# A change to a kernel

A Trainium2 kernel in raw Bass. Each change is traced through the code before it is run; then its result is given, and at the end why.

## The inputs

From the reference program:

~~~python
D_MODEL = 1024
BATCH = 1
SEQ = 1024
DEPTH = 2
DEC_BATCH = 8
DEC_SEQ = 16
PAST_LEN = 512
CHUNK = 64
N_MIXERS = 2
N_HGRN_LAYERS = (DEPTH + 1) // 2
N_GLA_LAYERS = DEPTH // 2
HGRN_EXPAND = 128
HGRN_HEADS = D_MODEL // HGRN_EXPAND
HGRN_DK = HGRN_EXPAND
HGRN_DV = D_MODEL // HGRN_HEADS
HGRN_FDIM = HGRN_HEADS * HGRN_DK
GLA_HEADS = 4
GLA_KEY_DIM = D_MODEL // 2
GLA_VAL_DIM = D_MODEL
GLA_DK = GLA_KEY_DIM // GLA_HEADS
GLA_DV = GLA_VAL_DIM // GLA_HEADS
GLA_GATE_RANK = 16
GLA_GATE_NORMALIZER = 16.0
D_FF = 2816
CONV_WIDTH = 3
ALPHA = (2.0 * DEPTH) ** 0.25
BETA = (8.0 * DEPTH) ** -0.25
LN_EPS = 1e-5
RMS_EPS = 1e-6
kernel_name = "hgrn2_gla_convffn_streaming_step"
~~~

The reference program's inputs, by name, type and shape:

~~~text
x_prompt: float32 [1, 1024, 1024]
x_sample: float32 [8, 16, 1024]
state_hgrn: float32 [1, 8, 8, 128, 128]
state_gla: float32 [1, 8, 4, 128, 256]
state_ffn_conv: float32 [2, 8, 2, 2816]
lb_param: float32 [3, 1024]
hgrn_w_in: float32 [1, 1024, 4096]
hgrn_w_out: float32 [1, 1024, 1024]
hgrn_norm_g: float32 [1, 128]
gla_w_in: float32 [1, 1024, 3088]
gla_w_gk2: float32 [1, 16, 512]
gla_b_gk2: float32 [1, 512]
gla_w_out: float32 [1, 1024, 1024]
gla_norm_g: float32 [1, 256]
ln_mix_g: float32 [2, 1024]
ln_mix_b: float32 [2, 1024]
ffn_w_up: float32 [2, 1024, 5632]
ffn_conv_w: float32 [2, 3, 2816]
ffn_conv_b: float32 [2, 2816]
ffn_w_down: float32 [2, 2816, 1024]
ln_ffn_g: float32 [2, 1024]
ln_ffn_b: float32 [2, 1024]
~~~

## The kernel

This version passes the check below. Parts that the changes do not touch are left out, as marked.

~~~python
import concourse.bass as bass
from concourse import mybir
from contextlib import ExitStack
P = 128
D = 1024
KD = D // P
PROMPT, STREAMS, STREAM_T = 1024, 8, 16
T = PROMPT + STREAMS * STREAM_T
NT = T // P
PT = PROMPT // P
CH = 384
NC = T // CH
TPC = CH // P
# ... lines 14 to 19 stand in the diff
ALPHA = 4.0 ** 0.25
LN_EPS, RMS_EPS = 1e-5, 1e-6
LEVELS = [64, 32, 16, 8, 4, 2, 1]
NL = len(LEVELS)
DEC_FROM = LEVELS.index(STREAM_T // 2)
UNIT = 1024
ROWS = 2 * STREAMS + 4
TAILS = 2 + 2 * STREAMS
# ... lines 28 to 30 left out
U_H = 0
U_WH = U_H + 4 * HEADS_H
U_F0 = U_WH + 8
U_R = U_F0 + 6 * GROUPS
U_G = U_R + 1
U_WG = U_G + 6 * HEADS_G
U_F1 = U_WG + 8
class Signal:
    def __init__(self, sem, per, base=0):
        self.sem, self.per, self.base = sem, per, base
    def at(self, i, k):
        return i * self.per + (self.base + k)
    def layer(self, n, passes):
        return Signal(self.sem, self.per, n * self.per * passes)
def build(nc, A, out):
# ... lines 46 to 48 left out
    with ExitStack() as ctx:
# ... lines 50 to 66 left out
        eps_rms = place("eps_rms", [P, 1], F32)
# ... lines 68 to 71 left out
        xt_hi = place("xt_hi", [P, KD, T], F32R)
        xt_lo = place("xt_lo", [P, KD, T], F32R)
        tm = place("tm", [P, NT, D], F32)
        ring_hi, ring_lo, ring_raw = [], [], []
# ... lines 76 to 81 left out
        att = {}
# ... lines 83 to 120 left out
        rt = tm[0:RANK, :, D - P:D]
# ... lines 122 to 139 left out
        bank = [ctx.enter_context(nc.psum_tensor(f"bank{i}", [P, 512], F32)) for i in range(8)]
        x2_dram = nc.dram_tensor("x2_scratch", (T, D), F32, kind="Internal").ap()
        def sem(name):
            return ctx.enter_context(nc.semaphore(name))
        const_in = sem("const_in")
        x_in = [sem(f"x_in{t}") for t in range(NT)]
        slot_in = [sem(f"slot_in{s}") for s in range(6)]
# ... lines 147 to 155 left out
        ln_std = sem("ln_std")
# ... lines 157 to 163 stand in the diff
        lnrow_in = sem("lnrow_in")
        prep = sem("prep")
# ... lines 166 to 181 stand in the diff
                        g=("z_proj", "z_abs", "z_min", "z_exp", "z_log", "scan_in", "k_ready"))
# ... lines 183 to 186 left out
        SIG = {"h": {k: Signal(sem(f"att_{k}"), v) for k, v in attention_signals("h", DV_H).items()}, "g": {}}
# ... lines 188 to 190 left out
        def ffn_signals():
            s = dict(a_pe=3, a_out=3, conv=3, gelu=1, b_pe=3, mult=3, h_hi=1, h_lo=1, prev=1, tail=2)
            sig = {k: Signal(sem(f"f_{k}"), v) for k, v in s.items()}
            sig["down"] = Signal(sem("f_down"), 2 * NT)
# ... lines 195 to 202 stand in the diff
        tails_dma = sem("tails_dma")
        def blocks(tile, m, n_tokens):
# ... lines 205 to 223 stand in the diff
        WR = 3 * D
# ... lines 225 to 253 left out
        def _(sp):
# ... lines 255 to 258 left out
            for r in range(3):
                sp.dma_start(att["h"]["lb"][:, :, r], A["lb_param"][r].rearrange("(h p) -> p h", p=P)).then_inc(const_in, 16)
            for t in range(NT):
                src = A["x_prompt"][0, t * P:(t + 1) * P, :] if t < PT else A["x_sample"].rearrange("b s d -> (b s) d")
# ... lines 263 to 275 stand in the diff
                        sp.wait_ge(S["vg_pe"].sem, S["vg_pe"].at(i - 1, S["vg_pe"].per))
                    for part, col in ((0, K["vc"]), (1, K["gc"])):
# ... lines 278 to 282 left out
                        sp.wait_ge(S["z_proj"].sem, S["z_proj"].at(i - 1, 3))
                    sp.dma_start(tile["wgk"][:, :], A["gla_w_gk2"][0][:, bass.ds(i * P, P)]).then_inc(S["wgk_in"].sem, 16)
# ... lines 285 to 294 left out
                sp.wait_ge(S["s0new"].sem, S["s0new"].at(i, STREAMS))
                sp.dma_start(K["stream_out"][:, bass.ds(i, 1), :, :].rearrange("b o k v -> k (b o) v"),
                             tile["s0"][:, :, :]).then_inc(S["stream_out"].sem, 16)
            def out_unit(w, u):
                half, kp = u // 4, u % 4
                sp.dma_start(ring_raw[u % 6][:, :].rearrange("p (k n) -> p k n", k=2),
# ... lines 301 to 307 stand in the diff
                    out_unit(w, u)
# ... lines 309 to 321 left out
            def up_units(layer, j, waits):
                F = {k: v.layer(layer, NFF) for k, v in FSIG.items()}
                for u in range(2):
                    for part, done in ((0, "a_pe"), (1, "b_pe")):
                        if waits:
                            sp.wait_ge(F[done].sem, (j * 2 + (u - 2)) * 3 + (F[done].base + 3))
                        sp.dma_start(ring_raw[2 * u + part][:, :].rearrange("p (k n) -> p k n", k=KD),
                                     A["ffn_w_up"][layer][:, bass.ds(j * (2 * P) + (part * FF + u * P), P)]
# ... lines 330 to 337 stand in the diff
            def lnrows(layer, kind, dst):
                for j, name in enumerate((f"ln_{kind}_g", f"ln_{kind}_b")):
# ... lines 340 to 368 left out
            sp.wait_ge(SIG["h"]["stream_out"].sem, SIG["h"]["stream_out"].at(HEADS_H, 0))
            ffn(0)
# ... lines 371 to 377 stand in the diff
                sp.dma_start(x2_dram[t * P:(t + 1) * P, :], tm[:, t, :]).then_inc(x2_out, 16)
            sp.dma_start(att["g"]["norm"][:, :], A["gla_norm_g"][0].partition_broadcast(P)).then_inc(const_in, 16)
# ... lines 380 to 401 left out
        def _(pool):
# ... lines 403 to 430 left out
            with pool.Fori(0, HEADS_H) as i:
                head_units(KIND["h"], i)
# ... lines 433 to 439 stand in the diff
            pool.memset(att["g"]["qz"][:, :, :], 0.0).then_inc(start_pool, 1)
            with pool.Fori(0, HEADS_G) as i:
# ... lines 442 to 445 left out
        def _(pe):
            def mm3(dst, w_hi, w_lo, x_hi, x_lo, start, stop):
                nc.tensor.matmul(dst, w_hi, x_hi, start=start, stop=False)
                nc.tensor.matmul(dst, w_hi, x_lo, start=False, stop=False)
                return nc.tensor.matmul(dst, w_lo, x_hi, start=False, stop=stop)
            def project_feature_major(slot, b0, done, width=P, before=None):
                for c in range(NC):
                    if before:
                        before(c)
                    for k in range(KD):
                        last = mm3(bank[b0 + c][0:width, 0:CH],
                                   ring_hi[slot][:, k * width:(k + 1) * width], ring_lo[slot][:, k * width:(k + 1) * width],
                                   xt_hi[:, k, c * CH:(c + 1) * CH], xt_lo[:, k, c * CH:(c + 1) * CH],
                                   k == 0, k == KD - 1)
                    last.then_inc(done, 1)
            def transpose_tile(t, job):
                for hf in range(2):
                    if job + hf >= 2:
                        pe.wait_ge(tj_lo, job + hf - 1)
                    for k in range(4):
                        kk = 4 * hf + k
# ... lines 467 to 476 stand in the diff
                    pe.wait_ge(unit_split, U + 1)
                    if not first:
# ... lines 479 to 489 stand in the diff
                        for x, t in enumerate(tiles):
                            last = nc.tensor.transpose(bank[b][:, x * P:(x + 1) * P], tile["c0"][:, t * P:(t + 1) * P], ident[:, :])
                        last.then_inc(S["kt_pe"].sem, 1)
                    for t in range(NT):
                        last = nc.tensor.matmul(bank[7][:, t:t + 1], tile["c1"][:, t * P:(t + 1) * P], ones[:, :],
                                                start=True, stop=True)
# ... lines 496 to 503 left out
                        last.then_inc(S["kvp_pe"].sem, 1)
# ... lines 505 to 509 left out
                        last = nc.tensor.matmul(bank[7][:, 0:dv], tile["qz"][:, s, :], tile["s0"][:, s, :],
                                                start=False, stop=(s == STREAMS - 1))
                    last.then_inc(S["odec_pe"].sem, 1)
                    wait("vz", p, 1)
                    for jb, b in zip(range(npj), (3, 4) if n == "h" else (5, 6, 3, 4)):
                        if n == "g":
                            wait("chain", p, (jb + 1) * per_job)
                        last = nc.tensor.matmul(bank[b][:, :], tile["kt"][:, PT, :],
# ... lines 518 to 536 stand in the diff
                    wait("qh", p, 1)
                    wait("o_add", p, 1)
                    if n == "g":
                        wait("s0new", p, STREAMS)
                    for jb in range(npj):
                        if jb >= 2:
                            wait("o_add", p, 1 + (jb - 1) * per_job)
                        for x in range(per_job):
# ... lines 545 to 547 left out
                            if c > 0:
                                last = nc.tensor.matmul(dst, tile["qh"][:, c * P:(c + 1) * P], tile["chain"][:, c - 1, :],
                                                        start=False, stop=True)
# ... lines 551 to 586 stand in the diff
                pe.wait_ge(S["final"].sem, S["final"].at(heads, 0))
# ... lines 588 to 607 left out
                for t in (NT - 2, NT - 1):
                    pe.wait_ge(ln_done, 2 * layer * NT + t + 1)
# ... lines 610 to 622 stand in the diff
                        pe.wait_ge(unit_split, unit + (2 * u + 1))
# ... lines 624 to 631 left out
                        pe.wait_ge(F["mult"].sem, F["mult"].at(f, 0))
# ... lines 633 to 666 left out
                pe.wait_ge(F["mult"].sem, F["mult"].at(NFF - 1, 3))
# ... lines 668 to 698 left out
        def _(act):
            def activate(*a, **k):
                return nc.scalar.activation(*a, **k)
# ... lines 702 to 706 left out
            def ln_rstd(t, n):
                act.wait_ge(ln_moments, n + 1)
                activate(log_var[:, t:t + 1], moments[:, t, 1:2], ACT.Ln, bias=eps_ln[:, :]).then_inc(ln_log, 1)
# ... lines 710 to 718 stand in the diff
                    return slice(c * CH, (c + 1) * CH)
                def token_keys():
                    p = i - 1
                    for jb, (b, t0, t1) in enumerate(((6, 0, 4), (3, 4, 8), (4, 8, 9))):
# ... lines 723 to 772 stand in the diff
                            activate(tile["c0"][:, cols(c)], bank[c][:, 0:CH], ACT.Abs, bias=tile["bcol"][:, :]
                                     ).then_inc(S["z_abs"].sem, 1)
                        wait("z_abs", i, 3)
# ... lines 776 to 825 stand in the diff
                job = job0 + 2 * NT
                for t in range(NT + 2):
                    if t < NT:
                        ln_rstd(t, 2 * layer * NT + t)
                    if t >= 2:
                        act.wait_ge(w_done, (2 * layer + 1) * NT + t - 1)
# ... lines 832 to 838 stand in the diff
                    f = j * 2 + u
                    for c in range(NC):
# ... lines 841 to 899 left out
        def _(dve):
            V = nc.vector
# ... lines 902 to 921 left out
            def attention(K, i, first, last_):
                n, dv = K["n"], K["dv"]
                S, tile = SIG[n], att[n]
                def wait(name, it, k):
                    dve.wait_ge(S[name].sem, S[name].at(it, k))
                def cols(c):
# ... lines 928 to 942 stand in the diff
                        V.tensor_scalar(tile["c1"][:, :], tile["c1"][:, :], tile["span"][:, bass.ds(i, 1), 0],
                                        tile["floor"][:, bass.ds(i, 1), 0], ALU.mult, ALU.add).then_inc(S["forget"].sem, 1)
# ... lines 945 to 947 left out
                        src = tile["c0"]
# ... lines 949 to 951 left out
                            V.tensor_scalar(tile["c1"][:, cols(c)], bank[c][:, 0:CH], tile["bcol"][:, :], 0.0,
                                            ALU.add, ALU.min).then_inc(S["z_min"].sem, 1)
                        wait("z_min", i, 3)
                        wait("z_log", i, 1)
                        V.tensor_tensor(tile["c1"][:, :], tile["c1"][:, :], tile["c0"][:, :], ALU.subtract
                                        ).then_inc(S["scan_in"].sem, 1)
                        wait("scan_in", i, 1)
                        src = tile["c1"]
                    V.tensor_tensor_scan(tile["b"][:, :], keep[:, :], src[:, :], 0.0, ALU.mult, ALU.add).then_inc(S["scanned"].sem, 1)
                    wait("scanned", i, 1)
                    def sub(x):
# ... lines 963 to 977 stand in the diff
                                        ALU.mult).then_inc(S["lvl"].sem, 1)
# ... lines 979 to 1003 stand in the diff
                    decay(x)
                wait("lvl_pe", i, NL - 1)
                wait("pred", i, preds_after(NL - 3))
                V.tensor_tensor(tile["c1"][:, :], tile["q"][:, :], tile["k"][:, :], ALU.mult).then_inc(S["prod"].sem, 1)
                place_scores(NL - 2)
                wait("lvl_pe", i, NL)
# ... lines 1010 to 1021 stand in the diff
                V.tensor_copy(tile["dec"][:, PT:PT + STREAMS],
                              tile["e"][:, PROMPT:T].rearrange("p (s n) -> p s n", n=STREAM_T)[:, :, STREAM_T - 1]
                              ).then_inc(S["dec"].sem, 1)
                wait("qh", i, 1)
                for s in range(STREAMS):
                    last = V.tensor_copy(tile["qz"][:, s, s * STREAM_T:(s + 1) * STREAM_T],
                                         tile["qh"][:, PROMPT + s * STREAM_T:PROMPT + (s + 1) * STREAM_T])
                last.then_inc(S["qz"].sem, 1)
                wait("kh_exp", i, 1)
                V.tensor_tensor(tile["c0"][:, :], tile["c0"][:, :], tile["k"][:, :], ALU.mult).then_inc(S["kh"].sem, 1)
# ... lines 1032 to 1035 left out
                def wait(name, it, k):
                    dve.wait_ge(S[name].sem, S[name].at(it, k))
# ... lines 1038 to 1055 left out
                                       ALU.mult, ALU.add).then_inc(S["o_add"].sem, 1)
# ... lines 1057 to 1062 left out
                                           ALU.mult, ALU.add).then_inc(S["s0new"].sem, 1)
            def add_diagonal(K, p):
# ... lines 1065 to 1067 left out
                for c in range(PT):
                    jb, x = c // per_job, c % per_job
                    if x == 0:
# ... lines 1071 to 1093 stand in the diff
                job = job0 + 2 * NT
                dve.wait_ge(lnrow_in, 32 * (2 * layer + 1))
                for half in range(2):
                    for t in range(NT + (2 if half else 0)):
# ... lines 1098 to 1109 left out
                        if half == 1 and t >= 2:
# ... lines 1111 to 1123 stand in the diff
                dve.wait_ge(params_rd, layer + 1)
# ... lines 1125 to 1154 left out
                        V.tensor_tensor(x, x, bank[3 + c][:, 0:CH], ALU.mult).then_inc(F["mult"].sem, 1)
# ... lines 1156 to 1164 left out
                def group(j, g, down):
# ... lines 1166 to 1172 left out
                    if down:
                        for t in range(NT):
                            if t == 0:
                                dve.wait_ge(AD.sem, AD.at(j - 1, 0))
# ... lines 1177 to 1183 stand in the diff
                    group(j + 1, 0, True)
                dve.wait_ge(AD.sem, AD.at(GROUPS - 1, 0))
# ... lines 1186 to 1246 left out
    level = _np.zeros((P, NL * 64), _np.float32)
# ... lines 1248 to 1270 left out
~~~

## The check

Each version is built for the chip and then run in the instruction-level simulator with its race detector on. The run must end, and the outputs must be finite and agree with the reference within bounds. A version can fail by a data race, a semaphore race, a deadlock, NaN or inf, wrong values, a read of memory that it has not written, or a refusal by the build. The simulator fills memory that was never written with NaN and refuses most reads of bytes that still belong to an earlier tile. The race detector takes semaphore waits and drains, with what follows from them, as order. Queue order serves between TensorE's matmuls and transposes, except in the row-tile case below; on another engine it does not order a compute instruction's write after an earlier compute instruction's read, whatever the distance. It also counts as data races, when nothing orders them, two engines on one PSUM bank and 32-partition quadrant, reads included; two matmuls from different row tiles of one tiling mode into one bank and quadrant; and two Pool instructions in which different Q7 cores both read or both write the same 16 partitions, the cores being counted from each operand's start partition. A wait on an engine's compute instruction covers its earlier compute instructions. Most reads of SBUF or PSUM bytes last written under another tensor's name are refused, padding included.

## Change 1, to the kernel above

~~~diff
--- before.py
+++ after.py
@@ -14,6 +14,7 @@
 FF = 2816
 NFF = FF // P
 GROUPS = NFF // 2
+DOWN_ALL = GROUPS * 2 * NT + 1
 HEADS_H, HEADS_G = 8, 4
 DV_H, DV_G = 128, 256
 RANK = 16
@@ -157,7 +158,6 @@
         ln_step = sem("ln_step")
         ln_a = sem("ln_apply")
         ln_done = sem("ln_done")
-        scaled = sem("scaled")
         res_in = [sem(f"res_in{t}") for t in range(NT)]
         x2_out = sem("x2_out")
         y_out = sem("y_out")
@@ -166,16 +166,14 @@
         start_dve = sem("start_dve")
         start_pool = sem("start_pool")
         def attention_signals(n, dv):
-            tpj = 512 // (2 * dv)
-            nvg = -(-NT // tpj)
             npj = PT * dv // 512
             s = dict(
                 q_proj=3, k_proj=3, z_proj=3, q_sig=3, k_sig=3, q_ready=3, k_ready=1, g_act=1,
                 log_f=1, z_abs=3, z_min=3, z_exp=1, z_log=1, scan_in=1, scanned=1,
-                sub=NL, exp=NL, lvl=NL, lvl_pe=NL, pred=NL + 4, e=1, dec=1, prod=1, qh=1, qz=1, kh_sub=2, kh_exp=1,
+                sub=NL, exp=NL, lvl=NL, lvl_pe=NL, pred=2 * NL + NL - DEC_FROM, e=1, dec=1, prod=1, qh=1, qz=1, kh_sub=2, kh_exp=1,
                 kh=1, kt_pe=3, kt=3, dots_pe=1, dots=1, vz=1, kvp_pe=npj, chain=PT, odec_pe=1,
-                kvd_pe=npj, s0new=STREAMS, o_pe=npj, o_add=NT, squares=NT, lss=1, rstd=1, final=NT,
-                gated=2 if n == "h" else 1, vg_pe=nvg, vg=nvg, forget=2,
+                kvd_pe=npj, s0new=STREAMS, o_pe=npj, o_add=NT, squares=NT, lss=1, rstd=1, gated_o=1, final=1,
+                gated=2 if n == "h" else 1, vg_pe=NT, vg=NT, forget=2,
             )
             s.update(s0_in=16, state_out=16, stream_out=16)
             only = dict(h=("q_sig", "k_sig", "log_f", "forget"),
@@ -195,8 +193,10 @@
             sig["added"] = Signal(sem("f_added"), 2 * NT)
             return sig
         FSIG = ffn_signals()
+        def ffn_sums(layer):
+            return (Signal(FSIG["down"].sem, 2 * NT, layer * DOWN_ALL + 1),
+                    Signal(FSIG["added"].sem, 2 * NT, layer * (DOWN_ALL - 1 + NT) + NT))
         rows_sem = sem("rows_in")
-        params_pe = sem("params_pe")
         params_rd = sem("params_ready")
         tails_pe = sem("tails_pe")
         tails_cp = sem("tails_copied")
@@ -205,19 +205,25 @@
             return tile[:, 0:n_tokens].rearrange("p (g w) -> p g w", w=2 * m)
         def level_tokens(level):
             return T if level >= DEC_FROM else PROMPT
-        def merged(n_vg):
-            order = []
-            for j in range(n_vg):
-                order.append(("vg", j))
-                order += [("level", x) for x in range(j * NL // n_vg, (j + 1) * NL // n_vg)]
-            return order
+        MERGED = [("level", 0), ("vg", 0), ("vg", 1)]
+        for x in range(1, NL):
+            MERGED += [("level", x), ("vg", x + 1)]
+        MERGED += [("vg", t) for t in range(NL + 1, NT)]
+        def vg_dst(dv, t):
+            slots = 2 * 512 // (2 * dv)
+            c = (t % slots) * 2 * dv
+            return bank[6 + c // 512][:, c % 512:c % 512 + 2 * dv]
+        def scores(x, t):
+            if t == PT:
+                return bank[4 + x % 2][:, 0:P]
+            return bank[2 * (x % 2) + t // 4][:, (t % 4) * P:(t % 4 + 1) * P]
         def preds_after(x):
-            return x + 1 + max(0, x - DEC_FROM + 1)
+            return 2 * (x + 1) + max(0, x - DEC_FROM + 1)
         KIND = {
-            "h": dict(n="h", heads=HEADS_H, dv=DV_H, tpj=2, unit0=U_H, units=4, scale=1.0, w=A["hgrn_w_in"][0],
+            "h": dict(n="h", heads=HEADS_H, dv=DV_H, first="k", second="q", unit0=U_H, units=4, scale=1.0, w=A["hgrn_w_in"][0],
                       qc=0, kc=D, vc=2 * D, gc=3 * D, state_in=A["state_hgrn"][0], state_out=out["hgrn_p"][0, 0],
                       stream_out=out["hgrn_s"][0]),
-            "g": dict(n="g", heads=HEADS_G, dv=DV_G, tpj=1, unit0=U_G, units=6, scale=1.0 / 16.0, w=A["gla_w_in"][0],
+            "g": dict(n="g", heads=HEADS_G, dv=DV_G, first="q", second="k", unit0=U_G, units=6, scale=1.0 / 16.0, w=A["gla_w_in"][0],
                       qc=0, kc=D // 2, vc=D, gc=2 * D, state_in=A["state_gla"][0], state_out=out["gla_p"][0, 0],
                       stream_out=out["gla_s"][0]),
         }
@@ -263,13 +269,14 @@
                 sp.dma_start(tm[:, t, :], src).then_inc(x_in[t], 16)
             def attention(K, i, first):
                 S, w, dv, tile = SIG[K["n"]], K["w"], K["dv"], att[K["n"]]
-                for s, col, done, cnt in ((0, K["qc"], "q_proj", 3), (1, K["kc"], "k_proj", 3)):
+                for s, x, cnt in ((0, K["first"], 3), (1, K["second"], 3)):
+                    src = w[:, bass.ds(i * P + K[x + "c"], P)].rearrange("(k p) n -> p k n", p=P)
+                    done = x + "_proj"
                     if not first:
                         sp.wait_ge(S[done].sem, S[done].at(i - 1, cnt))
                     elif K["n"] == "g" and s == 0:
                         sp.wait_ge(S["r_pe"].sem, 3)
-                    sp.dma_start(ring_raw[s][:, :].rearrange("p (k n) -> p k n", k=KD),
-                                 w[:, bass.ds(i * P + col, P)].rearrange("(k p) n -> p k n", p=P)).then_inc(slot_in[s], 16)
+                    sp.dma_start(ring_raw[s][:, :].rearrange("p (k n) -> p k n", k=KD), src).then_inc(slot_in[s], 16)
                 kk = UNIT // (2 * dv)
                 for u in range(KD // kk):
                     if not first and u == 0:
@@ -301,7 +308,8 @@
                              w[kp * 2 * P:(kp + 1) * 2 * P, half * 512:(half + 1) * 512].rearrange("(k p) n -> p k n", p=P)
                              ).then_inc(slot_in[u % 6], 16)
             def out_units_first(S, w, heads):
-                for u, (done, cnt) in enumerate((("q_proj", 3), ("k_proj", 3), ("vg_pe", S["vg_pe"].per))):
+                first, second = ("k_proj", "q_proj") if S is SIG["h"] else ("q_proj", "k_proj")
+                for u, (done, cnt) in enumerate(((first, 3), (second, 3), ("vg_pe", NT))):
                     sp.wait_ge(S[done].sem, S[done].at(heads - 1, cnt))
                     out_unit(w, u)
                 for u in range(3, 6):
@@ -330,8 +338,8 @@
                                      .rearrange("(k p) n -> p k n", p=P)).then_inc(slot_in[2 * u + part], 16)
             def down_units(layer, j, waits):
                 if waits:
-                    dn = FSIG["down"].layer(layer, GROUPS)
-                    sp.wait_ge(dn.sem, dn.at(j - 1, 2 * NT))
+                    dn = ffn_sums(layer)[0]
+                    sp.wait_ge(dn.sem, j * dn.per + dn.base)
                 for u in range(2):
                     sp.dma_start(ring_raw[4 + u][:, :], A["ffn_w_down"][layer][bass.ds(j * (2 * P) + u * P, P), :]
                                  ).then_inc(slot_in[4 + u], 16)
@@ -371,7 +379,7 @@
             sp.wait_ge(FSIG["a_pe"].sem, NFF * 3)
             sp.dma_start(ring_raw[0][:, 0:KD * RANK].rearrange("p (k n) -> p k n", k=KD),
                          A["gla_w_in"][0][:, WR:WR + RANK].rearrange("(k p) n -> p k n", p=P)).then_inc(slot_in[0], 16)
-            sp.wait_ge(FSIG["down"].sem, GROUPS * 2 * NT)
+            sp.wait_ge(FSIG["down"].sem, DOWN_ALL)
             sp.wait_ge(ln_done, 2 * NT)
             sp.wait_ge(tails_dma, 32)
             for t in range(NT):
@@ -433,7 +441,7 @@
             out_units(slot_base["wh"], U_WH)
             ffn_units(slot_base["f0"], U_F0)
             split(U_R, 0, 16 * (slot_base["r"][0] + 1), KD * RANK)
-            pool.wait_ge(FSIG["down"].sem, GROUPS * 2 * NT)
+            pool.wait_ge(FSIG["down"].sem, DOWN_ALL)
             pool.wait_ge(ln_done, 2 * NT)
             pool.wait_ge(tails_dma, 32)
             pool.memset(att["g"]["a"][:, :, :], 0.0)
@@ -467,10 +475,10 @@
                         last = nc.tensor.transpose(bank[4 + hf][:, k * P:(k + 1) * P], tm[:, t, kk * P:(kk + 1) * P], ident[:, :])
                     last.then_inc(tj_done, 1)
             def attention(K, i, first, last_):
-                n, dv, tpj = K["n"], K["dv"], K["tpj"]
+                n, dv = K["n"], K["dv"]
                 S, tile = SIG[n], att[n]
                 U = i * K["units"] + K["unit0"]
-                nvg, npj = S["vg_pe"].per, S["kvp_pe"].per
+                npj = S["kvp_pe"].per
                 def wait(name, it, k):
                     pe.wait_ge(S[name].sem, S[name].at(it, k))
                 if not last_:
@@ -479,11 +487,11 @@
                         wait("pred", i - 1, S["pred"].per)
                     def chunk_ready(c):
                         pe.wait_ge(tj_lo, 2 * TPC * (c + 1))
-                    project_feature_major(0, 0, S["q_proj"].sem, before=(chunk_ready if first and n == "h" else None))
+                    project_feature_major(0, 0, S[K["first"] + "_proj"].sem, before=(chunk_ready if first and n == "h" else None))
                 if not first:
                     p = i - 1
                     wait("kh", p, 1)
-                    wait("vg", p, nvg)
+                    wait("vg", p, NT)
                     if last_:
                         wait("pred", p, S["pred"].per)
                     for jb, (b, tiles) in enumerate(((6, range(0, 4)), (3, range(4, 8)), (4, range(8, 9)))):
@@ -518,19 +526,19 @@
                                                 tile["vz"][:, :, :].rearrange("p s v -> p (s v)")[:, jb * 512:(jb + 1) * 512],
                                                 start=True, stop=True)
                         last.then_inc(S["kvd_pe"].sem, 1)
+                if n == "g" and not last_:
+                    pe.wait_ge(S["wgk_in"].sem, S["wgk_in"].at(i, 16))
+                    pe.wait_ge(S["rt"].sem, 3)
+                    for c in range(NC):
+                        wait("q_ready", i, c + 1)
+                        nc.tensor.matmul(bank[c][:, 0:CH].rearrange("p (t n) -> p t n", n=P), tile["wgk"][:, :],
+                                         rt[:, c * TPC:(c + 1) * TPC, :], start=True, stop=True).then_inc(S["z_proj"].sem, 1)
                 if not last_:
                     pe.wait_ge(unit_split, U + 2)
                     if not first:
                         wait("s0new", i - 1, STREAMS)
                         wait("chain", i - 1, PT)
-                    project_feature_major(1, 3, S["k_proj"].sem)
-                    if n == "g":
-                        pe.wait_ge(S["wgk_in"].sem, S["wgk_in"].at(i, 16))
-                        pe.wait_ge(S["rt"].sem, 3)
-                        for c in range(NC):
-                            wait("q_ready", i, c + 1)
-                            nc.tensor.matmul(bank[c][:, 0:CH].rearrange("p (t n) -> p t n", n=P), tile["wgk"][:, :],
-                                             rt[:, c * TPC:(c + 1) * TPC, :], start=True, stop=True).then_inc(S["z_proj"].sem, 1)
+                    project_feature_major(1, 3, S[K["second"] + "_proj"].sem)
                 if not first:
                     p = i - 1
                     wait("chain", p, PT)
@@ -551,36 +559,33 @@
                         last.then_inc(S["o_pe"].sem, 1)
                 if not last_:
                     kk = UNIT // (2 * dv)
-                    for what, x in merged(nvg):
+                    slots = 512 // dv
+                    for what, x in MERGED:
                         if what == "vg":
                             if x == 0:
                                 pe.wait_ge(unit_split, U + K["units"])
-                                if not first:
-                                    wait("o_add", i - 1, NT)
-                            if x >= 2:
-                                wait("vg", i, x - 1)
-                            for y, t in enumerate(range(x * tpj, min(NT, (x + 1) * tpj))):
-                                dst = bank[6 + x % 2][:, y * 2 * dv:(y + 1) * 2 * dv]
-                                for k in range(KD):
-                                    s, c = 2 + k // kk, (k % kk) * 2 * dv
-                                    xh, xl = xt_hi[:, k, t * P:(t + 1) * P], xt_lo[:, k, t * P:(t + 1) * P]
-                                    last = mm3(dst, xh, xl, ring_hi[s][:, c:c + 2 * dv], ring_lo[s][:, c:c + 2 * dv],
-                                               k == 0, k == KD - 1)
+                            if x < slots and x % (slots // 2) == 0 and not first:
+                                wait("o_add", i - 1, NT - PT // 2 if x == 0 and n == "h" else NT)
+                            if x >= slots:
+                                wait("vg", i, x - slots + 1)
+                            dst = vg_dst(dv, x)
+                            for k in range(KD):
+                                s, c = 2 + k // kk, (k % kk) * 2 * dv
+                                xh, xl = xt_hi[:, k, x * P:(x + 1) * P], xt_lo[:, k, x * P:(x + 1) * P]
+                                last = mm3(dst, xh, xl, ring_hi[s][:, c:c + 2 * dv], ring_lo[s][:, c:c + 2 * dv],
+                                           k == 0, k == KD - 1)
                             last.then_inc(S["vg_pe"].sem, 1)
                         else:
-                            m, c = LEVELS[x], tile["c0"] if x % 2 == 0 else tile["c1"]
+                            c = tile["c0"] if x % 2 == 0 else tile["c1"]
                             if x == 0:
                                 wait("k_sig" if n == "h" else "k_ready", i, 3 if n == "h" else 1)
                                 wait("q_ready" if n == "h" else "z_min", i, 3)
                             wait("lvl", i, x + 1)
-                            if x >= 3:
-                                wait("pred", i, preds_after(x - 3))
+                            if x >= 2:
+                                wait("pred", i, preds_after(x - 2))
                             for t in range(PT + (1 if x >= DEC_FROM else 0)):
                                 ct = c[:, t * P:(t + 1) * P]
-                                dst = bank[x % 3][:, t * 64:(t + 1) * 64] if t < PT else bank[3 + x % 3][:, 0:64]
-                                last = nc.tensor.matmul(dst.rearrange("p (g w) -> p g w", w=m), ct,
-                                                        ct.rearrange("p (g w) -> p g w", w=2 * m)[:, :, m:2 * m],
-                                                        start=True, stop=True)
+                                last = nc.tensor.matmul(scores(x, t), ct, ct, start=True, stop=True)
                             last.then_inc(S["lvl_pe"].sem, 1)
             def out_projection(layer, unit0, job0):
                 S, heads = (SIG["h"], HEADS_H) if layer == 0 else (SIG["g"], HEADS_G)
@@ -610,13 +615,13 @@
                     transpose_tile(t, job + 2 * t)
             def ffn(layer, unit0, job0, job_next):
                 F = {k: v.layer(layer, NFF) for k, v in FSIG.items()}
-                DN, AD = FSIG["down"].layer(layer, GROUPS), FSIG["added"].layer(layer, GROUPS)
+                DN, AD = ffn_sums(layer)
                 pe.wait_ge(rows_sem, 48 * (layer + 1))
                 pe.wait_ge(w_added, (2 * layer + 2) * NT)
                 for f in range(NFF):
                     last = nc.tensor.transpose(bank[3][:, f * ROWS:(f + 1) * ROWS], rows_in[:, f * P:(f + 1) * P],
                                                ident[0:ROWS, 0:ROWS])
-                last.then_inc(params_pe, 1)
+                last.then_inc(DN.sem, 1)
                 def up(j, unit, first=False):
                     for u in range(2):
                         f = j * 2 + u
@@ -710,9 +715,8 @@
                 act.wait_ge(ln_log, n + 1)
                 activate(inv_std[:, t:t + 1], log_var[:, t:t + 1], ACT.Exp, scale=-0.5).then_inc(ln_std, 1)
             def attention(K, i, first, last_):
-                n, dv, tpj = K["n"], K["dv"], K["tpj"]
+                n, dv = K["n"], K["dv"]
                 S, tile = SIG[n], att[n]
-                nvg = S["vg_pe"].per
                 def wait(name, it, k):
                     act.wait_ge(S[name].sem, S[name].at(it, k))
                 def cols(c):
@@ -723,50 +727,70 @@
                         wait("kt_pe", p, jb + 1)
                         activate(tile["kt"][:, t0:t1, :], bank[b][:, 0:(t1 - t0) * P].rearrange("p (t n) -> p t n", n=P),
                                  ACT.Copy).then_inc(S["kt"].sem, 1)
+                def level(x):
+                    m, c = LEVELS[x], tile["c0"] if x % 2 == 0 else tile["c1"]
+                    v = blocks(c, m, level_tokens(x))
+                    wait("sub", i, x + 1)
+                    activate(v[:, :, 0:m], v[:, :, 0:m], ACT.Exp, scale=-K["scale"])
+                    activate(v[:, :, m:2 * m], v[:, :, m:2 * m], ACT.Exp, scale=K["scale"]).then_inc(S["exp"].sem, 1)
+                def squares():
+                    p = i - 1
+                    for x, t in enumerate([PT] + list(range(PT))):
+                        wait("o_add", p, x + 1)
+                        if x > 0:
+                            wait("squares", p, x)
+                        activate(tile["junk"][:, :], tile["v"][:, t, :], ACT.Square, accum_out=tile["ss"][:, t:t + 1]
+                                 ).then_inc(S["squares"].sem, 1)
+                def rms():
+                    p = i - 1
+                    wait("squares", p, NT)
+                    activate(tile["lss"][:, :], tile["ss"][:, :], ACT.Ln, scale=1.0 / dv, bias=eps_rms[:, :]).then_inc(S["lss"].sem, 1)
+                    wait("lss", p, 1)
+                    activate(tile["rstd"][:, :], tile["lss"][:, :], ACT.Exp, scale=-0.5).then_inc(S["rstd"].sem, 1)
+                def take_vg(t):
+                    wait("vg_pe", i, t + 1)
+                    if t == 0 and not first:
+                        wait("gated_o", i - 1, 1)
+                        wait("squares", i - 1, NT)
+                    src = vg_dst(dv, t)
+                    activate(tile["v"][:, t, :], src[:, 0:dv], ACT.Copy)
+                    activate(tm[:, t, bass.ds(i * dv, dv)], src[:, dv:2 * dv], ACT.Copy).then_inc(S["vg"].sem, 1)
+                if not first:
+                    wait("vg", i - 1, NT)
+                    g = tm[:, :, bass.ds((i - 1) * dv, dv)]
+                    if n == "h":
+                        activate(tile["gt"][:, :, :], g, ACT.Sigmoid).then_inc(S["g_act"].sem, 1)
+                    else:
+                        activate(g, g, ACT.Silu).then_inc(S["g_act"].sem, 1)
                 if n == "h":
                     if not first:
                         token_keys()
                     if not last_:
                         if not first:
                             wait("kvd_pe", i - 1, S["kvd_pe"].per)
-                            wait("vg", i - 1, nvg)
-                        for name, dst, b0 in (("q", tile["c0"], 0), ("k", tile["c1"], 3)):
-                            for c in range(NC):
-                                wait(name + "_proj", i, c + 1)
-                                activate(dst[:, cols(c)], bank[b0 + c][:, 0:CH], ACT.Sigmoid).then_inc(S[name + "_sig"].sem, 1)
-                    if not first:
-                        if last_:
-                            wait("vg", i - 1, nvg)
-                        activate(tile["gt"][:, :, :], tm[:, :, bass.ds((i - 1) * dv, dv)], ACT.Sigmoid).then_inc(S["g_act"].sem, 1)
-                    if not last_:
-                        wait("forget", i, 2)
-                        wait("q_ready", i, 3)
+                        for c in range(NC):
+                            wait("k_proj", i, c + 1)
+                            activate(tile["c1"][:, cols(c)], bank[c][:, 0:CH], ACT.Sigmoid).then_inc(S["k_sig"].sem, 1)
+                        wait("forget", i, 1)
                         activate(tile["c0"][:, :], tile["c1"][:, :], ACT.Ln).then_inc(S["log_f"].sem, 1)
+                        level(0)
+                        for c in range(NC):
+                            wait("q_proj", i, c + 1)
+                            activate(tile["q"][:, cols(c)], bank[3 + c][:, 0:CH], ACT.Sigmoid).then_inc(S["q_sig"].sem, 1)
                 else:
                     if not last_:
                         if not first:
                             wait("qh", i - 1, 1)
-                            wait("vg", i - 1, nvg)
                         for c in range(NC):
                             wait("q_proj", i, c + 1)
                             activate(tile["q"][:, cols(c)], bank[c][:, 0:CH], ACT.Copy, scale=float(P) ** -0.5
                                      ).then_inc(S["q_ready"].sem, 1)
+                        activate(tile["bcol"][:, :], tile["bgk"][:, bass.ds(i, 1)], ACT.Copy).then_inc(S["bcol"].sem, 1)
                     if not first:
                         token_keys()
                     if not last_:
-                        for c in range(NC):
-                            wait("k_proj", i, c + 1)
-                            last = activate(tile["k"][:, cols(c)], bank[3 + c][:, 0:CH], ACT.Copy)
-                        last.then_inc(S["k_ready"].sem, 1)
-                    if not first:
-                        if last_:
-                            wait("vg", i - 1, nvg)
-                        g = tm[:, :, bass.ds((i - 1) * dv, dv)]
-                        activate(g, g, ACT.Silu).then_inc(S["g_act"].sem, 1)
-                    if not last_:
                         if not first:
                             wait("kvd_pe", i - 1, S["kvd_pe"].per)
-                        activate(tile["bcol"][:, :], tile["bgk"][:, bass.ds(i, 1)], ACT.Copy).then_inc(S["bcol"].sem, 1)
                         wait("bcol", i, 1)
                         for c in range(NC):
                             wait("z_proj", i, c + 1)
@@ -776,50 +800,30 @@
                         activate(tile["c0"][:, :], tile["c0"][:, :], ACT.Exp, scale=-1.0).then_inc(S["z_exp"].sem, 1)
                         wait("z_exp", i, 1)
                         activate(tile["c0"][:, :], tile["c0"][:, :], ACT.Ln, bias=ones[:, :]).then_inc(S["z_log"].sem, 1)
-                def level(x):
-                    m, c = LEVELS[x], tile["c0"] if x % 2 == 0 else tile["c1"]
-                    v = blocks(c, m, level_tokens(x))
-                    wait("sub", i, x + 1)
-                    activate(v[:, :, 0:m], v[:, :, 0:m], ACT.Exp, scale=-K["scale"])
-                    activate(v[:, :, m:2 * m], v[:, :, m:2 * m], ACT.Exp, scale=K["scale"]).then_inc(S["exp"].sem, 1)
-                def head_norm():
-                    p = i - 1
-                    for x, t in enumerate([PT] + list(range(PT))):
-                        wait("o_add", p, x + 1)
-                        if x > 0:
-                            wait("squares", p, x)
-                        activate(tile["junk"][:, :], tile["v"][:, t, :], ACT.Square, accum_out=tile["ss"][:, t:t + 1]
-                                 ).then_inc(S["squares"].sem, 1)
-                    wait("squares", p, NT)
-                    activate(tile["lss"][:, :], tile["ss"][:, :], ACT.Ln, scale=1.0 / dv, bias=eps_rms[:, :]).then_inc(S["lss"].sem, 1)
-                    wait("lss", p, 1)
-                    activate(tile["rstd"][:, :], tile["lss"][:, :], ACT.Exp, scale=-0.5).then_inc(S["rstd"].sem, 1)
+                        level(0)
+                        for c in range(NC):
+                            wait("k_proj", i, c + 1)
+                            last = activate(tile["k"][:, cols(c)], bank[3 + c][:, 0:CH], ACT.Copy)
+                        last.then_inc(S["k_ready"].sem, 1)
+                if not first:
+                    squares()
                 if last_:
-                    head_norm()
+                    rms()
                     return
-                order = merged(nvg)
-                order.remove(("level", 0))
-                level(0)
-                if not first:
-                    head_norm()
-                for what, x in order:
-                    if what == "level":
-                        level(x)
-                        continue
-                    wait("vg_pe", i, x + 1)
-                    if x == 0 and not first:
-                        wait("final", i - 1, NT)
-                    t0, t1 = x * tpj, min(NT, (x + 1) * tpj)
-                    src = bank[6 + x % 2][:, 0:(t1 - t0) * 2 * dv].rearrange("p (t n) -> p t n", n=2 * dv)
-                    activate(tile["v"][:, t0:t1, :], src[:, :, 0:dv], ACT.Copy)
-                    activate(tm[:, t0:t1, bass.ds(i * dv, dv)], src[:, :, dv:2 * dv], ACT.Copy).then_inc(S["vg"].sem, 1)
-                wait("scanned", i, 1)
+                for t in range(NL - 1):
+                    level(t + 1)
+                    if t == 0 and not first:
+                        rms()
+                    take_vg(t)
                 if not first:
                     wait("o_add", i - 1, NT)
                     act.wait_ge(S["state_out"].sem, S["state_out"].at(i - 1, 16))
                 activate(tile["e"][:, :], tile["b"][:, :], ACT.Exp, scale=K["scale"]).then_inc(S["e"].sem, 1)
+                take_vg(NL - 1)
                 wait("kh_sub", i, 2)
                 activate(tile["c0"][:, :], tile["c0"][:, :], ACT.Exp, scale=-K["scale"]).then_inc(S["kh_exp"].sem, 1)
+                for t in range(NL, NT):
+                    take_vg(t)
             def out_projection(layer, job0):
                 for t in range(NT):
                     take_transposed(t, job0 + 2 * t)
@@ -832,7 +836,7 @@
                         take_transposed(t - 2, job + 2 * (t - 2))
             def ffn(layer, job_next):
                 F = {k: v.layer(layer, NFF) for k, v in FSIG.items()}
-                DN = FSIG["down"].layer(layer, GROUPS)
+                DN, _ = ffn_sums(layer)
                 def wait(name, f, k):
                     act.wait_ge(F[name].sem, F[name].at(f, k))
                 def tile(j, u, g, first=False):
@@ -928,15 +932,10 @@
                     return slice(c * CH, (c + 1) * CH)
                 if not first:
                     p = i - 1
-                    per_job = 512 // dv
+                    gate(K, p)
                     wait("dots_pe", p, 1)
                     V.tensor_copy(tile["dot"][:, :], bank[7][:, 0:NT]).then_inc(S["dots"].sem, 1)
                     chain_tail(K, p)
-                if not last_ and n == "h":
-                    for c in range(NC):
-                        wait("q_sig", i, c + 1)
-                        V.tensor_tensor(tile["q"][:, cols(c)], bank[c][:, 0:CH], tile["c0"][:, cols(c)], ALU.mult
-                                        ).then_inc(S["q_ready"].sem, 1)
                 if not last_:
                     if n == "h":
                         wait("k_sig", i, 3)
@@ -963,15 +962,19 @@
                         m, c = LEVELS[x], tile["c0"] if x % 2 == 0 else tile["c1"]
                         if x >= 2:
                             wait("lvl_pe", i, x - 1)
-                            wait("pred", i, preds_after(x - 3) if x >= 3 else 0)
+                            if x >= 3:
+                                wait("pred", i, preds_after(x - 3))
                         b = blocks(tile["b"], m, level_tokens(x))
                         V.tensor_tensor(blocks(c, m, level_tokens(x)), b, b[:, :, m - 1:m].to_broadcast([P, b.shape[1], 2 * m]),
                                         ALU.subtract).then_inc(S["sub"].sem, 1)
                     def decay(x):
                         m, c = LEVELS[x], tile["c0"] if x % 2 == 0 else tile["c1"]
                         v = blocks(c, m, level_tokens(x))
-                        if x == 0 and n == "g":
-                            wait("k_ready", i, 1)
+                        if x == 0:
+                            if n == "g":
+                                wait("k_ready", i, 1)
+                            else:
+                                wait("q_ready", i, 3)
                         wait("exp", i, x + 1)
                         V.tensor_tensor(v[:, :, 0:m], v[:, :, 0:m], blocks(tile["k"], m, level_tokens(x))[:, :, 0:m], ALU.mult)
                         V.tensor_tensor(v[:, :, m:2 * m], v[:, :, m:2 * m], blocks(tile["q"], m, level_tokens(x))[:, :, m:2 * m],
@@ -979,25 +982,34 @@
                     def place_scores(x):
                         m = LEVELS[x]
                         mask = level_mask[:, x * 64:(x + 1) * 64].rearrange("p (g w) -> p g w", w=m)
-                        parts = [(0, PT, bank[x % 3][:, :])]
+                        parts = [(0, 4, bank[2 * (x % 2)]), (4, 8, bank[2 * (x % 2) + 1])]
                         if x >= DEC_FROM:
-                            parts.append((PT, NT, bank[3 + x % 3][:, 0:64]))
+                            parts.append((PT, NT, bank[4 + x % 2]))
                         for t0, t1, ps in parts:
                             nt = t1 - t0
                             dst = tile["a"][:, t0:t1, :].rearrange("p t (g w) -> p t g w", w=2 * m)[:, :, :, m:2 * m]
+                            src = ps[:, 0:nt * P].rearrange("p (t g w) -> p t g w", t=nt, w=2 * m)[:, :, :, m:2 * m]
                             msk = mask.unsqueeze(1).to_broadcast([P, nt, 64 // m, m])
-                            V.copy_predicated(dst, msk, ps.rearrange("p (t g w) -> p t g w", t=nt, w=m)).then_inc(S["pred"].sem, 1)
+                            V.copy_predicated(dst, msk, src).then_inc(S["pred"].sem, 1)
                     sub(0)
+                    if n == "h":
+                        for c in range(NC):
+                            wait("q_sig", i, c + 1)
+                            V.tensor_tensor(tile["q"][:, cols(c)], bank[3 + c][:, 0:CH], tile["q"][:, cols(c)], ALU.mult
+                                            ).then_inc(S["q_ready"].sem, 1)
+                    decay(0)
                 if not first:
                     add_diagonal(K, i - 1)
                 if not last_:
-                    decay(0)
                     sub(1)
                 if not first:
-                    gate_and_norm(K, i - 1)
+                    apply_gate(K, i - 1)
+                if not last_:
+                    decay(1)
+                if not first:
+                    apply_rms(K, i - 1)
                 if last_:
                     return
-                decay(1)
                 for x in range(2, NL):
                     sub(x)
                     place_scores(x - 2)
@@ -1010,12 +1022,12 @@
                 wait("pred", i, preds_after(NL - 2))
                 bp = tile["b"][:, 0:PROMPT].rearrange("p (t n) -> p t n", n=P)
                 bs = tile["b"][:, PROMPT:T].rearrange("p (s n) -> p s n", n=STREAM_T)
-                V.tensor_tensor(tile["c0"][:, 0:PROMPT].rearrange("p (t n) -> p t n", n=P), bp,
-                                bp[:, :, P - 1:P].to_broadcast([P, PT, P]), ALU.subtract).then_inc(S["kh_sub"].sem, 1)
                 V.tensor_tensor(tile["c0"][:, PROMPT:T].rearrange("p (s n) -> p s n", n=STREAM_T), bs,
                                 bs[:, :, STREAM_T - 1:STREAM_T].to_broadcast([P, STREAMS, STREAM_T]), ALU.subtract
                                 ).then_inc(S["kh_sub"].sem, 1)
                 place_scores(NL - 1)
+                V.tensor_tensor(tile["c0"][:, 0:PROMPT].rearrange("p (t n) -> p t n", n=P), bp,
+                                bp[:, :, P - 1:P].to_broadcast([P, PT, P]), ALU.subtract).then_inc(S["kh_sub"].sem, 1)
                 wait("e", i, 1)
                 V.tensor_tensor(tile["qh"][:, :], tile["q"][:, :], tile["e"][:, :], ALU.mult).then_inc(S["qh"].sem, 1)
                 V.tensor_copy(tile["dec"][:, 0:PT], tile["e"][:, 0:PROMPT].rearrange("p (t n) -> p t n", n=P)[:, :, P - 1])
@@ -1071,23 +1083,28 @@
                         dve.wait_ge(S["o_pe"].sem, S["o_pe"].at(p, jb + 1))
                     V.scalar_tensor_tensor(tile["v"][:, c, :], tile["v"][:, c, :], tile["dot"][:, c:c + 1],
                                            bank[6 + jb % 2][:, x * dv:(x + 1) * dv], ALU.mult, ALU.add).then_inc(S["o_add"].sem, 1)
-            def gate_and_norm(K, p):
+            def gate(K, p):
                 n, dv = K["n"], K["dv"]
                 S, tile = SIG[n], att[n]
                 g = tm[:, :, bass.ds(p * dv, dv)]
-                def wait(name, k):
-                    dve.wait_ge(S[name].sem, S[name].at(p, k))
-                wait("g_act", 1)
+                dve.wait_ge(S["g_act"].sem, S["g_act"].at(p, 1))
                 if n == "h":
                     V.tensor_tensor(g, g, tile["gt"][:, :, :], ALU.mult).then_inc(S["gated"].sem, 1)
-                    wait("gated", 1)
+                    dve.wait_ge(S["gated"].sem, S["gated"].at(p, 1))
                 V.tensor_tensor(g, g, tile["norm"][:, :].unsqueeze(1).to_broadcast([P, NT, dv]), ALU.mult).then_inc(S["gated"].sem, 1)
-                wait("gated", 2 if n == "h" else 1)
-                wait("rstd", 1)
-                for t in range(NT):
-                    gt = tm[:, t, bass.ds(p * dv, dv)]
-                    V.scalar_tensor_tensor(gt, tile["v"][:, t, :], tile["rstd"][:, t:t + 1], gt, ALU.mult, ALU.mult
-                                           ).then_inc(S["final"].sem, 1)
+            def apply_gate(K, p):
+                dv, S, tile = K["dv"], SIG[K["n"]], att[K["n"]]
+                g = tm[:, :, bass.ds(p * dv, dv)]
+                dve.wait_ge(S["gated"].sem, S["gated"].at(p, S["gated"].per))
+                dve.wait_ge(S["o_add"].sem, S["o_add"].at(p, NT))
+                V.tensor_tensor(g, g, tile["v"][:, :, :], ALU.mult).then_inc(S["gated_o"].sem, 1)
+            def apply_rms(K, p):
+                dv, S, tile = K["dv"], SIG[K["n"]], att[K["n"]]
+                g = tm[:, :, bass.ds(p * dv, dv)]
+                dve.wait_ge(S["gated_o"].sem, S["gated_o"].at(p, 1))
+                dve.wait_ge(S["rstd"].sem, S["rstd"].at(p, 1))
+                V.tensor_tensor(g, g, tile["rstd"][:, :].unsqueeze(2).to_broadcast([P, NT, dv]), ALU.mult
+                                ).then_inc(S["final"].sem, 1)
             def out_projection(layer, job0):
                 for t in range(NT):
                     take_transposed(t, job0 + 2 * t)
@@ -1111,13 +1128,13 @@
                             take_transposed(t - 2, job + 2 * (t - 2))
                             scale_residual(t - 2, layer)
             def scale_residual(t, layer):
-                V.tensor_scalar(tm[:, t, :], tm[:, t, :], ALPHA, None, ALU.mult).then_inc(scaled, 1)
+                V.tensor_scalar(tm[:, t, :], tm[:, t, :], ALPHA, None, ALU.mult).then_inc(FSIG["added"].sem, 1)
             def ffn(layer, job_next):
                 F = {k: v.layer(layer, NFF) for k, v in FSIG.items()}
-                DN, AD = FSIG["down"].layer(layer, GROUPS), FSIG["added"].layer(layer, GROUPS)
+                DN, AD = ffn_sums(layer)
                 def wait(name, f, k):
                     dve.wait_ge(F[name].sem, F[name].at(f, k))
-                dve.wait_ge(params_pe, layer + 1)
+                dve.wait_ge(DN.sem, DN.at(0, 0))
                 V.tensor_copy(params[:, :, :], bank[3][:, 0:NFF * ROWS].rearrange("p (f r) -> p f r", r=ROWS)).then_inc(params_rd, 1)
                 for u in range(2):
                     V.memset(ax[u][:, 0:2], 0.0)
@@ -1177,7 +1194,6 @@
                             add_down(j - 1, t)
                     split(j * 2 + 1, 1, g)
                 group(0, 0, False)
-                dve.wait_ge(scaled, NT * (layer + 1))
                 with dve.Fori(0, GROUPS // 2) as pair:
                     j = pair * 2 + 1
                     group(j, 1, True)
~~~

### Trace

Step 1. Hunks in order.
- DOWN_ALL = 11*2*9+1 = 199.
- Semaphore `scaled` goes; the counts of pred, vg_pe, vg, final and gated_o change.
- `ffn_sums` folds `params_pe` into `down` and `scaled` into `added`.
- `MERGED`, `vg_dst` (banks 6 and 7) and `scores` (banks 0-5) are new, and `preds_after` changes.
- SP: load order of slots 0 and 1 by `first`/`second`, and new totals for `down`. Pool: the same total.
- PE: first/second projection, z_proj moved up, vg per token tile, full 128-column score matmuls.
- ACT: reordered sigmoid and silu, q sigmoid into `q`, `level(0)` early, `take_vg(t)` per tile.
- DVE: `gate`, `apply_gate` and `apply_rms` replace `gate_and_norm`; `place_scores` reads strided banks; kh_sub halves swap; ffn waits change.

Step 2. Do the counts agree? DEC_FROM = LEVELS.index(8) = 3. `place_scores` increments 2 times for levels 0-2 and 3 times for 3-6: 6+12 = 18. pred = 14+7-3 = 18, and preds_after(6) = 14+4 = 18. vg and vg_pe are 9, one per token tile. final is 1, and `S["final"].at(heads, 0)` counts one per head. These agree.

Step 3. ffn sums. In layer 0 `last.then_inc(DN.sem, 1)` brings down to 1, and DVE waits `DN.at(0, 0)` = 1. Eleven groups add 198, giving 199 = DOWN_ALL. Layer 1 has base 200, one more than 199, which is its own params increment. For j=1, `j * dn.per + dn.base` = 19, i.e. 1 + 18. `added`: nine scalings, then 198; base 9 in layer 0 and 207+9 = 216 in layer 1. Both kinds of increment come from DVE, so one engine feeds the semaphore. No mismatch.

Step 4. Score banks. Level x writes banks 2(x%2), 2(x%2)+1 and 4+x%2. Level 0 writes banks 0 and 1, level 1 banks 2 and 3, level 2 banks 0 and 1 again after `wait("pred", i, preds_after(x - 2))` = 2. Before level 0, h waits k_sig 3 (banks 0-2 read by ACT) and q_ready 3 (banks 3-5 read by DVE). For g, k_ready 1 covers banks 3-5 and z_min 3 covers banks 0-2, with z_abs waited by DVE before it. Level 3 adds bank 5 and level 4 bank 4; level 5 reuses bank 5 after preds_after(3) = 9, which includes the third copy. The banks are held apart.

Step 5. Can the wider score products break the values? Unused columns are products of halves already scaled by exp of nonpositive differences, and only columns m:2m of each block are copied, under the mask. The source slice has 128 columns per tile and the view is t, g, w=2m, matching the destination. Nothing wrong here.

Step 6. In h, `wait("forget", i, 1)` replaces 2. The printed first forget increment is on the write of c1, and Ln reads c1. The second increment's line is left out; Ln writes only c0. No fault can be read off the print.

Step 7. Is there a deadlock in the new order? PE runs L0, v0, v1, L1, v2, L2, v3 and on. For g, slots = 2, so v2 waits vg 1. ACT gives it after level(1), which needs sub 2; DVE does sub(1) after decay(0), needing only exp 1. v3 waits vg 2, after level(2), needing sub(2), which needs lvl_pe 1 from L0. The last, v8, waits vg 7, given by take_vg(6) after e; e itself waits for the previous o_add and state_out. No cycle appears.

Step 8. Do PE and ACT meet in banks 6 and 7? For h, dv = 128, so slots = 1024//256 = 4 and c = (t%4)*256. Tile 0 goes to bank 6 columns 0:256, tile 1 to bank 6 columns 256:512, tiles 2 and 3 to bank 7, tile 4 back to bank 6. So two tiles share a bank, while `last.then_inc(S["vg_pe"].sem, 1)` now fires per tile. In the old code one increment covered both tiles (tpj=2), and the ACT read followed the whole bank.

ACT reads tile 0 with `wait("vg_pe", i, t + 1)`, value 1 in head 0, then `activate(tile["v"][:, t, :], src[:, 0:dv], ACT.Copy)` from bank 6. PE's MERGED puts ("vg", 1) directly after ("vg", 0). For x = 1 there is no o_add wait (1 % 2 is 1) and no vg wait (1 < 4), so its 24 matmuls write bank 6, all 128 partitions, with vg_pe already at 1.

Step 9. Does some other wait put that read after v1? In `for t in range(NL - 1)`, ACT runs level(1) before take_vg(0). level(1) waits sub 2. DVE's sub(1) has no lvl_pe wait, since x < 2, and follows decay(0), whose waits are exp 1 and q_ready 3. None needs PE beyond the q projection. rms in later heads waits squares of the previous head, also before v1. So nothing orders v1's writes and tile 0's read, in either direction. A PSUM access by TensorE and ScalarE in one bank and quadrant collides even on disjoint columns, as the Trainium skill's PSUM page says.

Step 10. Middle trip: tile 2 is read from bank 7 after level(3), whose sub 4 comes after lvl_pe 2 (L1). PE's v3 into bank 7 comes after L2, which lvl_pe 2 does not cover. L2's own wait on lvl 3 reaches only back to level(2), before take_vg(2). Unordered again. The reuse v4 against take_vg(0) and take_vg(1) does close: L3 waits lvl 4, through exp 4, which follows both reads on ACT. Tile 4 is read after level(5), whose lvl_pe 4 is L3, while v5 follows L4: unordered. For g each tile has its own bank and `wait("vg", i, x - slots + 1)` guards the reuse.

Step 11. Remaining places. `wait("o_add", i - 1, NT - PT // 2 ...)` = 5 for h: the decode tile plus four from bank 6, then NT before bank 7 at x = 2; closed. `v` is overwritten by take_vg(0) after gated_o and all squares of the previous head; closed. `apply_rms` waits gated_o and rstd; closed.

Step 12. The forecast rests on steps 8 to 10. In the first HGRN head, PE's second vg tile and ACT's copy of the first share bank 6 with no order between them. The lack of order holds on every schedule and is met before any later layer. Values would probably be right otherwise, so the expected failure is a PSUM bank race.

Verdict before the run: it fails with a data race (chance of passing: 5 in 100).

### Result

The version failed with a data race.

~~~text
PsumBankConflict: PSUM bank conflict (core 0): Activation READ(bank6) and the earlier PE WRITE(bank6) both use PSUM bank 6, partitions 0-31, and nothing orders them: the earlier instruction is PE instruction #267 and engine Activation is only synchronized with PE instructions through #248.
Prior Instruction I-1318 :  PE Matmult out=[dt.float32@bank6_set+256:[[512, 128], [1, 256]]] in=[dt.float32r@ring_hi3_72_set+512:[[1024, 128], [1, 256]], dt.float32r@xt_hi_60_set+7040:[[9216, 128], [1, 128]]] start_tensor_calc=False stop_tensor_calc=False tile_size=(128, 128) tile_position=(0, 0) 
Current Instruction I-7842 : ACT Activation wait:S[att_vg_pe]>=1 out=[dt.float32@h_v_90_set:[[1152, 128], [1, 128]]] in=[dt.float32@bank6_set:[[512, 128], [1, 128]], 0, 1, 0] func=ActivationFunctionType.Copy 
~~~

## Trying a fix

Step 8 found this. PE instruction #267 writes bank6 from column 256, HGRN's tile 1, while Activation, waiting only att_vg_pe>=1 and synchronized through PE #248, reads tile 0. Steps 9 and 10 exclude rescue. Separate alternating banks, with `slots` at 2, cure every tile pair.

~~~diff
--- before.py
+++ after.py
@@ -211,7 +211,5 @@
         MERGED += [("vg", t) for t in range(NL + 1, NT)]
         def vg_dst(dv, t):
-            slots = 2 * 512 // (2 * dv)
-            c = (t % slots) * 2 * dv
-            return bank[6 + c // 512][:, c % 512:c % 512 + 2 * dv]
+            return bank[6 + t % 2][:, 0:2 * dv]
         def scores(x, t):
             if t == PT:
@@ -560,5 +558,5 @@
                 if not last_:
                     kk = UNIT // (2 * dv)
-                    slots = 512 // dv
+                    slots = 2
                     for what, x in MERGED:
                         if what == "vg":
~~~

Tile x now enters its bank only after `vg` reaches x - 1, so the copy of tile x - 2 is complete; the neighbouring tile uses the other bank. In HGRN, tile 1 waits for all of `o_add` before bank 7, and DVE supplies that before sub(1), without needing level 1. Tile 8 waits vg 7, which take_vg(6) gives. The counts stay 9. The remaining risk is a second fault in the reordered head or in left-out lines. Chance of passing: 80 in 100.

The patched version passed the check.

The run confirms that the conflict is gone and that the one `slots` of 2 ends without deadlock in both mixers; the patched version was not run on a chip. The patch cures the fault. HGRN gives up its four tile slots: tile 2 now waits for `vg` 1, and after the first head tile 1 waits for all nine `o_add`. That last wait holds only when `not first`, which the forecast leaves out. GLA's banks and waits are unchanged.

## Why change 1 failed

The rule is that of the message and of the Trainium skill's PSUM page: two engines may not use one bank and quadrant unordered, even on disjoint columns. There a TensorE write and a ScalarE read that meet in time raise PSUM_COLLISION, and the read can return wrong data, so a chip would be exposed too (not run). Before the change, one increment covered both tiles of a bank, and `wait("vg", i, x - 1)` held back the refill.

The trace in hindsight. The forecast was right, by the right cause: steps 8 and 9 decided it.

Step 7 is false in "needing only exp 1": for g, `decay(0)` also has `wait("k_ready", i, 1)`. That needs the k projection, which PE issues before level 0, so no cycle follows.

Step 4 says z_abs is "waited by DVE", but the only printed `wait("z_abs", i, 3)` is ACT's; the DVE lines before `z_min` are left out. Step 6 also rests on a left-out line, and says so.

The later pairs of step 10 (v3 with tile 2, v5 with tile 4) recount correctly but are not named by the message. The patched version keeps each pair in different banks.

To carry over. When a change makes a completion signal finer than a PSUM bank, check that the next write into that bank and the other engine's read of the first part are ordered, one way or the other, if they share a quadrant, even if the columns are disjoint.
